# A change to a kernel

A Trainium2 kernel in Tile. Each change is traced through the code before it is run; then its result is given, and at the end why.

## The inputs

From the reference program:

~~~python
D_MODEL = 1024
BATCH = 1
SEQ = 128
DEPTH = 2
DEC_BATCH = 1
DEC_SEQ = 1024
PAST_LEN = 128
GRID_W = 64
EPS = 1e-6
N_BRANCH = 3
BRANCH_DIM = 512
CONV_DIM = BRANCH_DIM
CONV_K = 3
N_HEADS = 8
QK_NOPE = 64
QK_ROPE = 32
V_HEAD = 64
Q_LORA = 384
KV_LORA = 256
MLA_LATENT = KV_LORA + QK_ROPE
MLA_V_WIDTH = N_HEADS * V_HEAD
ROPE_THETA = 10000.0
Q_BLOCK = 128
POOL_WINDOWS = (2, 4, 8, 16)
N_POOL = 4
POOL_GROUP = 128
POOL_DIM = N_POOL * POOL_GROUP
SPLIT_SIZES = (CONV_DIM, CONV_DIM, CONV_DIM, CONV_DIM, Q_LORA, MLA_LATENT, MLA_V_WIDTH, POOL_DIM, POOL_DIM, N_BRANCH * D_MODEL)
W_IN_COLS = sum(SPLIT_SIZES)
kernel_name = 'hybrid_diffusion_conv_mla_pool_step'
_drawn_inputs = setup_inputs
def setup_inputs(seed: int = 0) -> dict:
    key = jax.random.key(seed)
    ks = jax.random.split(key, 24)
    def nrm(k, shape, s):
        return jax.random.normal(k, shape, jnp.float32) * s
    def gain(k, shape):
        return 1.0 + 0.1 * jax.random.normal(k, shape, jnp.float32)
    return {
        'x_prompt': nrm(ks[0], (BATCH, SEQ, D_MODEL), 1.0),
        'x_sample': nrm(ks[1], (DEC_BATCH, DEC_SEQ, D_MODEL), 1.0),
        'cache_mla_latent': nrm(ks[2], (DEC_BATCH, DEPTH, PAST_LEN, MLA_LATENT), 1.0),
        'c': nrm(ks[3], (DEC_BATCH, D_MODEL), 1.0),
        'c_ctx': nrm(ks[4], (D_MODEL,), 1.0),
        'w_mod': nrm(ks[5], (DEPTH, D_MODEL, 3 * D_MODEL), 0.5 * D_MODEL ** -0.5),
        'b_mod': nrm(ks[6], (DEPTH, 3 * D_MODEL), 0.02),
        'g_pre': gain(ks[7], (DEPTH, D_MODEL)),
        'g_post': gain(ks[8], (DEPTH, D_MODEL)),
        'w_in': nrm(ks[9], (DEPTH, D_MODEL, W_IN_COLS), D_MODEL ** -0.5),
        'conv_w': nrm(ks[10], (DEPTH, CONV_K, CONV_DIM), CONV_K ** -0.5),
        'conv_b': nrm(ks[11], (DEPTH, CONV_DIM), 0.01),
        'g_q': gain(ks[12], (DEPTH, Q_LORA)),
        'w_uq': nrm(ks[13], (DEPTH, Q_LORA, N_HEADS * (QK_NOPE + QK_ROPE)), Q_LORA ** -0.5),
        'g_kv': gain(ks[14], (DEPTH, KV_LORA)),
        'w_ukv': nrm(ks[15], (DEPTH, KV_LORA, N_HEADS * (QK_NOPE + V_HEAD)), KV_LORA ** -0.5),
        'pool_w': nrm(ks[16], (DEPTH, N_POOL, POOL_GROUP, POOL_GROUP), POOL_GROUP ** -0.5),
        'pool_scale': gain(ks[17], (DEPTH, POOL_DIM)),
        'w_branch': nrm(ks[18], (DEPTH, N_BRANCH, BRANCH_DIM, D_MODEL), BRANCH_DIM ** -0.5),
        'w_o': nrm(ks[19], (DEPTH, D_MODEL, D_MODEL), D_MODEL ** -0.5),
    }
def setup_inputs(seed=0):
    import zlib
    import numpy as np
    out = dict(_drawn_inputs(seed))
    spreads = {}
    factors = {'cache_mla_latent': 8.0, 'conv_b': 22.133, 'g_q': 8.0}
    for name, (base, spread) in spreads.items():
        noise = np.random.default_rng([zlib.crc32(name.encode()), seed]).standard_normal(out[name].shape)
        drawn = base * np.exp(spread * noise) if base else spread * noise
        out[name] = __import__('jax').numpy.asarray(drawn.astype(out[name].dtype))
    for name, factor in factors.items():
        out[name] = (out[name] * factor).astype(out[name].dtype)
    return out
~~~

## The kernel

This version passes the check below. Parts that the changes do not touch are left out, as marked.

~~~python
from collections import deque
from contextlib import ExitStack
import numpy as np
import concourse.bass as bass
import concourse.tile as tile
from concourse import mybir
from concourse._compat import with_exitstack
F32 = mybir.dt.float32
F32R = mybir.dt.float32r
AF = mybir.ActivationFunctionType
ALU = mybir.AluOpType
AX = mybir.AxisListType
L = 2
DM = 1024
EPS = 1e-6
SM_SCALE = 96.0 ** -0.5
WINDOWS = (2, 4, 8, 16)
NS = 44
NH = 12
POOL_SUBS = (3, 6, 9, 12)
MS, ME = 1, 11
SW = 1040
EARLY = (0, 1, 2, 3, 4, 5, 6, 7, 25)
V_GPRE, V_GPOST, V_BMOD, V_CW, V_CB, V_GQ, V_GKV, V_PSC, V_END = 0, 8, 16, 40, 52, 56, 59, 61, 65
@with_exitstack
def hybrid_step_kernel(ctx: ExitStack, tc: tile.TileContext, I, O):
    nc = tc.nc
    pe, act, dve, pool, sp = nc.tensor, nc.scalar, nc.vector, nc.gpsimd, nc.sync
    const = ctx.enter_context(tc.tile_pool(name="const", bufs=1))
    cpool = ctx.enter_context(tc.tile_pool(name="cols", bufs=8))
    spool = ctx.enter_context(tc.tile_pool(name="slots", bufs=NS))
    hpool = ctx.enter_context(tc.tile_pool(name="halves", bufs=NH))
    ppool = ctx.enter_context(tc.tile_pool(name="psum", bufs=8, space=bass.MemoryType.PSUM))
    dpool = ctx.enter_context(tc.tile_pool(name="dram", bufs=1, space=bass.MemoryType.DRAM))
    cnt = [0]
    def nm(p):
        cnt[0] += 1
        return f"{p}{cnt[0]}"
    def S(dt=F32):
        return spool.tile([128, SW], dt, tag="s", name=nm("s"))
    def H(dt=F32):
        return hpool.tile([128, 512], dt, tag="h", name=nm("h"))
    def PS():
        return ppool.tile([128, 512], F32, tag="p", name=nm("p"))
    def C(n=16):
        return cpool.tile([128, n], F32, tag="c", name=nm("c"), padded_shape=[128, 24])
    def f(ap):
        return ap.bitcast(F32)
    def a_copy(out, in_):
        act.copy(out=out, in_=in_)
    table = [None]
    def a_fn(out, in_, func, scale=1.0, bias=0.0):
        if func in (AF.Exp, AF.Ln):
            if table[0] != "e":
                act.preload_act_table_set("natural_log_exp_and_others")
            table[0] = "e"
        elif func in (AF.Silu, AF.Sigmoid):
            table[0] = func
        act.activation(out=out, in_=in_, func=func, scale=scale, bias=bias)
    def p_copy(out, in_):
        pool.tensor_scalar(out=out, in0=in_, scalar1=1.0, scalar2=0.0, op0=ALU.mult, op1=ALU.add)
    def d_copy(out, in_):
        dve.tensor_copy(out=out, in_=in_)
    def tt(eng, out, in0, in1, op):
        eng.tensor_tensor(out=out, in0=in0, in1=in1, op=op)
    def sub(out, in0, in1, eng=None):
        tt(eng or dve, out, in0, in1, ALU.subtract)
    def mul(out, in0, in1, eng=None):
        tt(eng or dve, out, in0, in1, ALU.mult)
    def add(out, in0, in1, eng=None):
        tt(eng or dve, out, in0, in1, ALU.add)
    def stt(out, in0, scalar, in1, op0, op1):
        dve.scalar_tensor_tensor(out=out, in0=in0, scalar=scalar, in1=in1, op0=op0, op1=op1)
    def ts(out, in0, s1, s2, op0=ALU.mult, op1=ALU.add, eng=None):
        (eng or dve).tensor_scalar(out=out, in0=in0, scalar1=s1, scalar2=s2, op0=op0, op1=op1)
    def mm(out, lhsT, rhs, start, stop):
        pe.matmul(out=out, lhsT=lhsT, rhs=rhs, start=start, stop=stop)
    def mm3(out, a, b, start, stop):
        mm(out, a[0], b[0], start, False)
        mm(out, a[1], b[0], False, False)
        mm(out, a[0], b[1], False, stop)
    late = deque()
    now = [0]
    def put(out, in_, wait=3):
        late.append((now[0] + wait, out, in_))
    def step():
        now[0] += 1
        while late and late[0][0] <= now[0]:
            _, out, in_ = late.popleft()
            sp.dma_start(out=out, in_=in_)
    def flush():
        while late:
            _, out, in_ = late.popleft()
            sp.dma_start(out=out, in_=in_)
    bg = deque()
    def spawn(gen):
        bg.append(gen)
        return gen
    def tick():
        step()
        for g in list(bg):
            if next(g, "end") == "end":
                bg.remove(g)
    def adv(g, n):
        for _ in range(n):
            next(g, None)
    def finish(*gens):
        for g in gens:
            for _ in g:
                pass
            if g in bg:
                bg.remove(g)
# ... lines 113 to 119 left out
    def w_add(key, ap):
        wspec.append((key, ap))
    def w_load():
        i = wdma[0]
        if i >= wlim[0]:
            return
        n = wspec[i][1].shape[1]
        st = S()
        sp.dma_start(out=st[:, 0:n], in_=wspec[i][1])
        wstage[i] = st
        wdma[0] += 1
    def pump(n=1):
        for _ in range(n):
# ... lines 133 to 138 left out
            n_ = ap.shape[1]
            st = wstage.pop(i)
            hi, lo = S(F32R), S(F32R)
            if i % 3 == 1:
                a_copy(hi[:, 0:n_], st[:, 0:n_])
            else:
                p_copy(hi[:, 0:n_], st[:, 0:n_])
            sub(lo[:, 0:n_], st[:, 0:n_], f(hi[:, 0:n_]))
            wtile[key] = (hi, lo)
            wspl[0] += 1
    lead = [6]
    freed = [0]
    def fill():
        while wspl[0] - freed[0] < lead[0] and wspl[0] < wlim[0]:
            pump(1)
    def rel(n=1):
        freed[0] += n
        fill()
    def w_get(key):
        while key not in wtile:
            pump(1)
        return wtile[key]
    class WG:
        def __init__(self, name, ntiles, kn, ncols, ktot):
            self.keys = [name + (i,) for i in range(ntiles)]
            self.kn, self.ncols, self.ktot = kn, ncols, ktot
        def get(self, k, c0, c1):
            hi, lo = w_get(self.keys[k // self.kn])
            o = (k % self.kn) * self.ncols
            return hi[:, o + c0:o + c1], lo[:, o + c0:o + c1]
    GROUPS = {}
    for l in range(L):
        def reg(name, src, ntiles, kn, ncols, ktot, l=l):
            g = WG((l,) + name, ntiles, kn, ncols, ktot)
            for i in range(ntiles):
                w_add(g.keys[i], src(i))
            GROUPS[(l,) + name] = g
        def rbr(n, g, l=l):
            reg(("br", n, g), lambda i: I["w_br"][l, n, g, i], 2, 2, 512, 4)
# ... lines 178 to 184 left out
        for g in range(2):
            reg(("wo", g), lambda i: I["w_o"][l, g, i], 4, 2, 512, 8)
        wend.append(len(wspec))
    d_part = dpool.tile([8, 2, 128, 512], F32, name="d_part")
    d_gate = dpool.tile([3, 8, 2, 128, 512], F32, name="d_gate")
    d_bz = dpool.tile([4, 2, 128, 512], F32, name="d_bz")
    d_bzp = dpool.tile([128, 512], F32, name="d_bzp")
    d_partp = dpool.tile([2, 128, 512], F32, name="d_partp")
    d_gatep = dpool.tile([3, 128, 1024], F32, name="d_gatep")
    d_t = dpool.tile([4, 2, 128, 512], F32, name="d_t")
    d_zb = dpool.tile([4, 2, 128, 512], F32, name="d_zb")
    d_ya = dpool.tile([2, 4, 128, 1024], F32, name="d_ya")
    d_yc = dpool.tile([2, 4, 128, 1024], F32, name="d_yc")
    d_u = dpool.tile([4, 2, 128, 512], F32, name="d_u")
    d_z = dpool.tile([4, 2, 128, 512], F32, name="d_z")
    d_kvq = dpool.tile([6, 2, 128, 512], F32, name="d_kvq")
    d_tzp = dpool.tile([128, 1024], F32, name="d_tzp")
    d_uzp = dpool.tile([128, 1024], F32, name="d_uzp")
    d_kvqp = dpool.tile([128, 768], F32, name="d_kvqp")
    d_p1 = dpool.tile([len(EARLY), 128, 512], F32, name="d_p1")
    d_gp = dpool.tile([L, 2, 128, 512], F32, name="d_gp")
    d_x = dpool.tile([2, 4, 128, 1024], F32, name="d_x")
    d_xp = dpool.tile([128, 1024], F32, name="d_xp")
    ident = const.tile([128, 128], F32, name="ident")
    ones = const.tile([128, 128], F32, name="ones")
    invc = const.tile([128, 64], F32, name="invc")
    sel = const.tile([128, 129], F32, name="sel")
    vec = [const.tile([128, V_END], F32, name=f"vec{l}") for l in range(L)]
    cols = [[const.tile([128, 24], F32, name=f"cols{l}_{s}") for s in range(2)] for l in range(L)]
    c32 = const.tile([128, 8, 32], F32, name="c32")
    def A_(l, s, k):
        return cols[l][s][:, k:k + 1]
    def B_(l, s, k):
        return cols[l][s][:, 8 + k:9 + k]
    def G_(l, s, k):
        return cols[l][s][:, 16 + k:17 + k]
    def v_(l, o, k):
        return vec[l][:, o + k:o + k + 1]
    def mod_k(ps, k, w):
        g = 32 * (k % 4)
        mm(ps[g:g + 32, :], c32[:, k, :], w, k < 4, k >= 4)
    def mod_rows(ps):
        rows = H()
        a_copy(rows, ps)
        return rows
    def mod_cols(l, j, rows):
# ... lines 231 to 251 left out
        if j >= 4:
# ... lines 253 to 263 left out
            mul(br, br, gr)
            put(d_gp[l, g], br)
    def mod_bg(todo):
        for l, j in todo:
# ... lines 268 to 280 left out
    def rstd(ps, n, w=512):
        a, r, t = H(), H(), H()
        ts(a[:, 0:w], ps, 1.0 / n, EPS)
        a_fn(t[:, 0:w], a[:, 0:w], AF.Ln)
        a_fn(r[:, 0:w], t[:, 0:w], AF.Exp, scale=-0.5)
        mul(t[:, 0:w], a[:, 0:w], r[:, 0:w])
        stt(t[:, 0:w], t[:, 0:w], -0.5, r[:, 0:w], ALU.mult, ALU.mult)
        stt(r[:, 0:w], t[:, 0:w], 1.5, r[:, 0:w], ALU.add, ALU.mult)
        return r
    def rstd_col(s, n, eng=None):
        c = C(4)
        a, t, r = c[:, 0:1], c[:, 1:2], c[:, 2:3]
        ts(a, s, 1.0 / n, EPS, eng=eng)
        a_fn(t, a, AF.Ln)
        a_fn(r, t, AF.Exp, scale=-0.5)
        mul(t, a, r, eng=eng)
        mul(t, t, r, eng=eng)
        ts(t, t, -0.5, 1.5, eng=eng)
        mul(r, r, t, eng=eng)
        return r
    def bsum(h):
        ps = PS()
        mm(ps, ones, h, True, True)
        return ps
    def sq_acc(acc, src, first, eng=None):
        if first:
            acc = S()
            a_fn(acc[:, 0:1024], src[:, 0:1024], AF.Square)
            return acc
        q = S()
        a_fn(q[:, 0:1024], src[:, 0:1024], AF.Square)
        add(acc[:, 0:1024], acc[:, 0:1024], q[:, 0:1024], eng=eng)
        return acc
    def fold(acc):
        h = H()
        add(h, acc[:, 0:512], acc[:, 512:1024])
        return h
    X = {}
    hf = {}
    def hn_f32(l, c, kp, x, r, on_pool=False):
        if c == 0:
# ... lines 322 to 324 left out
            k, o = 2 * kp + j, slice(512 * j, 512 * j + 512)
            stt(x[:, o], x[:, o], A_(l, 1, k), r, ALU.mult, ALU.mult)
            if c == 0:
                a_fn(hi[:, o], x[:, o], AF.Identity, bias=B_(l, 1, k))
        for j in range(2):
            k, o = 2 * kp + j, slice(512 * j, 512 * j + 512)
            if c == 0 or on_pool:
                ts(x[:, o], x[:, o], 1.0, B_(l, 1, k), eng=pool)
            else:
                a_fn(x[:, o], x[:, o], AF.Identity, bias=B_(l, 1, k))
        if c == 0:
            sub(lo[:, 0:1024], x[:, 0:1024], f(hi[:, 0:1024]))
        hf[c, kp] = x
    def hn_first(l, c, xt, kps):
        for kp in kps:
            hi, lo = S(F32R), S(F32R)
            X[f"{1 + kp // 2}1"][kp % 2] = (hi, lo)
            for j in range(2):
                k, o = 2 * kp + j, 512 * j
                x = xt[kp][:, o:o + 512]
                a_fn(hi[:, o:o + 512], x, AF.Identity, scale=A_(l, 1, k), bias=B_(l, 1, k))
                ts(x, x, A_(l, 1, k), B_(l, 1, k), eng=pool)
                sub(lo[:, o:o + 512], x, f(hi[:, o:o + 512]))
            hf[c, kp] = xt[kp]
    def x_new():
        for n in ("11", "21", "22", "T1", "T2", "T3", "T4"):
            X[n] = [None, None]
    def t_gen():
        n = slice(0, 1024)
        def put(name, j, x):
            hi, lo = S(F32R), S(F32R)
            a_copy(hi[:, n], x[:, n])
            sub(lo[:, n], x[:, n], f(hi[:, n]))
            X[name][j] = (hi, lo)
        t1, t2 = [S(), S()], [S(), S()]
        b11, b21, b12, b22 = ([hf[c, 2 * h + j] for j in range(2)] for c in range(2) for h in range(2))
        for j in range(2):
            sub(t1[j][:, n], b12[j][:, n], b11[j][:, n])
            sub(t2[j][:, n], b22[j][:, n], t1[j][:, n])
        for j in range(2):
            sub(b21[j][:, n], b21[j][:, n], t2[j][:, n], eng=pool)
        for j in range(2):
            put("T2", j, t2[j])
        yield
        for j in range(2):
            sub(b12[j][:, n], b22[j][:, n], b12[j][:, n], eng=pool)
        for j in range(2):
            put("T1", j, t1[j])
        yield
        for j in range(2):
            put("T3", j, b12[j])
        yield
        for j in range(2):
            put("22", j, b22[j])
        yield
        for j in range(2):
            put("T4", j, b21[j])
    hnp = {}
    def hnp_gen(l, xp, gaps=2):
        q, c = S(), C(1)
        act.activation(out=q[:, 0:1024], in_=xp[:, 0:1024], func=AF.Square, accum_out=c)
        r = rstd_col(c, DM, pool)
        ts(xp[:, 0:1024], xp[:, 0:1024], r, 0.0, eng=pool)
        for _ in range(gaps):
            yield
        hi, lo = S(F32R), S(F32R)
        hnp["t"] = (hi, lo)
        for g in range(2):
            pt = PS()
            for i in range(4):
                k = 4 * g + i
                pe.transpose(out=pt[:, 128 * i:128 * i + 128], in_=xp[:, 128 * k:128 * k + 128], identity=ident)
            e = H()
            for i in range(4):
                k, o = 4 * g + i, 128 * (4 * g + i)
                ts(e[:, 128 * i:128 * i + 128], pt[:, 128 * i:128 * i + 128], A_(l, 0, k), B_(l, 0, k))
            a_copy(hi[:, 512 * g:512 * g + 512], e)
            sub(lo[:, 512 * g:512 * g + 512], e, f(hi[:, 512 * g:512 * g + 512]))
    def hnp_get(k):
        hi, lo = hnp["t"]
        return hi[:, 128 * k:128 * k + 128], lo[:, 128 * k:128 * k + 128]
    def prod_m(G, m, src, c, ps=None, k0=0, k1=None):
        ps = ps or PS()
        for k in range(k0, k1 or G.ktot):
            mm3(ps, G.get(k, 128 * m, 128 * m + 128), src(c, k), k == 0, k == G.ktot - 1)
        return ps
    def prod_k(G, src, c, nm_, last=True):
        pss = [PS() for _ in range(nm_)]
        for t in range(len(G.keys)):
            for m in range(nm_):
                for k in range(t * G.kn, min(G.ktot, (t + 1) * G.kn)):
                    mm3(pss[m], G.get(k, 128 * m, 128 * m + 128), src(c, k), k == 0, k == G.ktot - 1)
                if m < nm_ - 1:
                    tick()
            if last:
                rel()
            tick()
        return pss
    def prod_p(G, srcp, mid=None):
        ps = PS()
        for k in range(G.ktot):
            if mid and k == 2:
                mid()
            a, w = srcp(k), G.get(k, 0, G.ncols)
            o = ps[:, 0:G.ncols]
            mm(o, a[0], w[0], k == 0, False)
            mm(o, a[0], w[1], False, False)
            mm(o, a[1], w[0], False, k == G.ktot - 1)
        return ps
    class Pair:
        def __init__(self, l, p, kind):
            self.l, self.p, self.kind = l, p, kind
            self.gen = self.prep()
        def prep(self):
# ... lines 439 to 449 left out
            def part(x, j):
                return x[:, 0:1024].rearrange("p (i j c)->p i j c", i=4, j=2)[:, :, j, :]
            def split_(x, j=None, on_act=True):
                hi, lo = S(F32R), S(F32R)
                x, h, w = (t[:, 0:1024] if j is None else part(t, j) for t in (x, hi, lo))
                (a_copy if on_act else p_copy)(h, x)
                sub(w, x, f(h))
                return hi, lo
            if self.kind != "early":
                s = [S(), S()]
                add(part(s[0], 0), part(raw[0], 1), part(raw[1], 1), eng=pool)
                sub(part(s[0], 1), part(raw[0], 0), part(raw[0], 1), eng=pool)
                yield
                sub(part(s[1], 0), part(s[0], 0), part(raw[0], 0))
                sub(part(s[1], 1), part(raw[1], 0), part(s[1], 0))
                yield
            self.w = [None, None]
            if self.kind != "late":
                self.w[0] = split_(raw[0])
                yield
            if self.kind != "early":
                self.s = [None, None]
                for i in (1, 0):
                    self.s[i] = split_(s[i], on_act=i == 1)
                    yield
            self.w[1] = split_(raw[1], 1 if self.kind == "late" else None)
        def load_p1(self):
            self.p1 = H()
            sp.dma_start(out=self.p1, in_=d_p1[EARLY.index(self.p)])
        def prod(self, w, half, name):
            ps = PS()
            for i in range(4):
                o, q = 256 * i + 128 * half, slice(512 * (i % 2), 512 * (i % 2) + 512)
                hi, lo = X[name][i // 2]
                mm3(ps, (w[0][:, o:o + 128], w[1][:, o:o + 128]), (hi[:, q], lo[:, q]), i == 0, i == 3)
            return ps
        def prompt(self):
            ps = PS()
            for k in range(8):
                a, o = hnp_get(k), 256 * (k % 4)
                w = [t[:, o:o + 256] for t in self.w[k // 4]]
                mm(ps[:, 0:256], a[0], w[0], k == 0, False)
                mm(ps[:, 0:256], a[0], w[1], False, False)
                mm(ps[:, 0:256], a[1], w[0], False, k == 7)
            return ps[:, 0:256]
    preps = deque()
    def ahead(cur, n):
        step()
        i = 0
        for u in list(preps):
            if u is cur:
                continue
            if i >= n:
                return
            i += 1
            if next(u.gen, "end") != "end":
                return
    def ready(u):
        for _ in u.gen:
            pass
        if u in preps:
            preps.remove(u)
    def early(l, units, epis, mid, pend):
        for b in range(0, len(units), 3):
            us = units[b:b + 3]
            for u in us:
                ready(u)
            p1 = []
            for u in us:
                h = H()
                a_copy(h, u.prod(u.w[0], 0, "11"))
                act.dma_start(out=d_p1[EARLY.index(u.p)], in_=h)
                p1.append(h)
                if mid:
                    next(mid, None)
                ahead(None, 3)
                if u is us[1]:
                    tick()
            for u, h in zip(us, p1):
                v = H()
                add(v, u.prod(u.w[1], 0, "21"), h)
                epis[u.p][0](0, 0, v)
                ahead(None, 3)
                if u is not us[1]:
                    tick()
            finish(*pend)
            for u in us:
                epis[u.p][1](u.prompt())
                ahead(None, 3)
                tick()
            mid, pend = None, ()
    def run(l, u, epi, nxt=None, hooks=()):
        hooks = list(hooks)
        def after(t=False):
            ahead(u, 1)
            if hooks:
                hooks.pop(0)()
            if t:
                tick()
        ready(u)
        if nxt and nxt.kind == "late":
            nxt.load_p1()
        if u.kind == "full":
            p = H()
            a_copy(p, u.prod(u.w[0], 0, "11"))
            after()
            v = H()
            add(v, u.prod(u.w[1], 0, "21"), p)
            epi[0](0, 0, v)
            after()
            epi[1](u.prompt())
            after(True)
        else:
            p = u.p1
        add(p, u.prod(u.s[1], 0, "T2"), p)
        after()
        p5 = u.prod(u.s[0], 0, "T1")
        v = H()
        add(v, p5, p)
        after(True)
        add(p, u.prod(u.s[0], 1, "T3"), p)
        w = H()
        add(w, p5, p)
        epi[0](1, 1, w)
        after()
        add(v, u.prod(u.s[1], 1, "22"), v)
        epi[0](0, 1, v)
        after(True)
        add(p, u.prod(u.w[1], 1, "T4"), p)
        epi[0](1, 0, p)
        after(True)
        for h in hooks:
            h()
    def keep(dst, dstp, func):
        def epi(j, c, x):
            if func:
                a_fn(x, x, func)
            if func:
                act.dma_start(out=dst(j, c), in_=x)
            else:
                put(dst(j, c), x)
        def epip(ps):
            h = H()
            if func:
                a_fn(h[:, 0:256], ps, func)
            else:
                a_copy(h[:, 0:256], ps)
            act.dma_start(out=dstp, in_=h[:, 0:256])
        return epi, epip
    def keep_uz(g):
        def epi(j, c, x):
            if j:
                a_fn(x, x, AF.Silu)
            if j:
                act.dma_start(out=d_z[g, c], in_=x)
            else:
                put(d_u[g, c], x)
        def epip(ps):
            h = H()
            a_copy(h[:, 0:128], ps[:, 0:128])
            a_fn(h[:, 128:256], ps[:, 128:256], AF.Silu)
            act.dma_start(out=d_uzp[:, 256 * g:256 * g + 256], in_=h[:, 0:256])
        return epi, epip
    def keep_prod(dst, dstp, func):
        got = {}
        def epi(j, c, x):
            if j == 0 and func:
                a_fn(x, x, func)
            if c not in got:
                got[c] = x
                return
            y = got.pop(c)
            mul(x, x, y, eng=pool)
            put(dst[c], x)
        def epip(ps):
            h = H()
            if func:
                a_fn(h[:, 0:128], ps[:, 0:128], func)
            else:
                a_copy(h[:, 0:128], ps[:, 0:128])
            mul(h[:, 128:256], ps[:, 128:256], h[:, 0:128])
            put(dstp, h[:, 128:256])
        return epi, epip
    def pairs(l):
# ... lines 634 to 649 left out
    SOURCE = [(g, h) for g in (4, 5, 9, 10, 0, 1, 2, 3) for h in range(2)]
    SOURCE += [(11, 0), (11, 1), (12, 0)] + [(g, h) for g in (6, 7, 8) for h in range(2)]
    SOURCE += [(12, 1), (13, 0), (13, 1), (14, 0)]
    ORDER = list(range(8, 16)) + list(range(19, 23)) + [16, 17, 18, 23, 24, 26, 27, 28]
    def units_of(l):
        e = [Pair(l, p, "early") for p in EARLY]
        preps.extend(e)
        return e
    def in_phase(l, e, mid, pend):
        epis = pairs(l)
        u = [Pair(l, p, "full") for p in ORDER] + [Pair(l, p, "late") for p in EARLY]
        preps.extend(u)
        early(l, e, epis, mid, pend)
        if l == 0:
            spawn(gmod)
        finish(*[g for g in pend])
        ya, yp, ypc = [], S(F32R), []
        def load_ya(m):
            ya.append((S(F32R), S(F32R)))
            for i in range(2):
                pool.dma_start(out=ya[m][i][:, 0:1024], in_=d_ya[i, m])
        def first_w():
            wlim[0] = wend[l]
            lead[0] = 3
            fill()
        g1 = g2 = None
        for i, x in enumerate(u):
            last = x is u[-1]
            hooks = []
            if last:
                finish(g1)
                flush()
                hooks = [first_w] + [lambda m=m: load_ya(m) for m in range(4)]
            run(l, x, epis[x.p], None if last else u[i + 1], hooks)
# ... lines 684 to 687 left out
            if x.p == 28:
                ypc.append(S(F32R))
                g2 = spawn(p_conv(l, yp, ypc[0]))
        finish(g2)
        return ya, yp, ypc[0]
    def conv_gen(l):
        n = 1024
        flush()
        for m in range(4):
            t, v = S(), S()
# ... lines 698 to 712 left out
            split(hi[:, 0:n], lo[:, 0:n], v[:, 0:n])
            put(d_ya[0, m], f(hi[:, 0:n]))
            put(d_ya[1, m], f(lo[:, 0:n]))
            yield
        flush()
        yield from s_pool(l)
    def p_conv(l, yp, ypc):
        tz = S()
        sp.dma_start(out=tz[:, 0:1024], in_=d_tzp)
        for _ in range(3):
# ... lines 723 to 740 left out
    def split(hi, lo, src, hi32=None):
        a_copy(hi, src)
        sub(lo, src, f(hi) if hi32 is None else hi32)
    def yp_get(yp):
        return lambda k: (yp[:, 128 * k:128 * k + 128], yp[:, 512 + 128 * k:640 + 128 * k])
    def y_get(y):
        return lambda c, k: (y[k][0][:, 512 * c:512 * c + 512], y[k][1][:, 512 * c:512 * c + 512])
    def merge(l, n, y, yp, first, hooks=()):
        hooks = list(hooks)
        todo = [(g, c, m) for g in range(2) for c in range(2) for m in range(4)]
        got = deque()
        def fetch():
            if not todo:
                return
            g, c, m = todo.pop(0)
            t = S()
            sp.dma_start(out=t[:, 0:512], in_=d_gate[n, 4 * g + m, c])
            if not first:
                sp.dma_start(out=t[:, 512:1024], in_=d_part[4 * g + m, c])
            got.append((t, d_part[4 * g + m, c]))
        def out(ps):
            t, dst = got.popleft()
            x = t[:, 0:512]
            mul(x, ps, x)
            if not first:
                add(x, x, t[:, 512:1024], eng=pool)
            put(dst, x)
            fetch()
        fetch(), fetch(), fetch()
        for g in range(2):
            B = GROUPS[l, "br", n, g]
            t = S()
            sp.dma_start(out=t[:, 0:512], in_=d_gatep[n][:, 512 * g:512 * g + 512])
            if not first:
                sp.dma_start(out=t[:, 512:1024], in_=d_partp[g])
            for m in range(4):
                out(prod_m(B, m, y_get(y), 0))
                if hooks:
                    hooks.pop(0)()
                tick()
            ps = prod_p(B, yp_get(yp))
            x = t[:, 0:512]
            mul(x, ps, x)
            if not first:
                add(x, x, t[:, 512:1024], eng=pool)
            put(d_partp[g], x)
            tick()
            pss = prod_k(B, y_get(y), 1, 4)
            for m in range(4):
                out(pss[m])
        flush()
# ... lines 792 to 806 left out
    def pooled(u, gi, n, tiles):
        d, o = window_sum(u, gi, n, tiles)
        means(d, o, u, gi, n)
        return o
    def means(d, o, u, gi, n):
        w = WINDOWS[gi]
        stt(o[:, 0:n], d[:, 8:8 + n], 1.0 / w, u[:, 8:8 + n], ALU.mult, ALU.subtract)
        h = w // 2
        mul(o[:, 0:h], d[:, 8:8 + h], invc[:, 16 * gi:16 * gi + h])
        sub(o[:, 0:h], o[:, 0:h], u[:, 8:8 + h])
        if h > 1:
            e = h - 1
            mul(o[:, n - e:n], d[:, 8 + n - e:8 + n], invc[:, 16 * gi + 8:16 * gi + 8 + e])
            sub(o[:, n - e:n], o[:, n - e:n], u[:, 8 + n - e:8 + n])
    PW = {}
    def s_pool(l):
        raw, pw = H(), (H(F32R), H(F32R))
        sp.dma_start(out=raw, in_=I["pool_w"][l])
        PW[l] = pw
        for gi in range(4):
# ... lines 827 to 848 left out
            for c in range(2):
# ... lines 850 to 854 left out
                split(yh, yl, e)
                put(d_yc[0, gi][:, a], f(yh))
                put(d_yc[1, gi][:, a], f(yl))
                yield
    def p_pool(l, yp):
        uz = S()
        sp.dma_start(out=uz[:, 0:1024], in_=d_uzp)
        for _ in range(3):
# ... lines 863 to 896 left out
    def kvq_post(l):
        R = {"ckv": [(S(F32R), S(F32R)) for _ in range(2)], "pp": S(F32R), "qn": {}}
# ... lines 899 to 904 left out
        def past():
            pk = H()
            sp.dma_start(out=pk[:, 0:256], in_=I["past"][l])
            for r0 in (0, 64):
                sp.dma_start(out=krpast[r0:r0 + 32, 0:128], in_=I["past_r"][l])
            yield
            split(pp[:, 0, :, 128:256], pp[:, 1, :, 128:256], pk[:, 0:256].rearrange("p (k t)->p k t", k=2))
        def rope(c):
            o = 512 * c
            x, t, u = H(), H(), H()
            sp.dma_start(out=x, in_=d_kvq[2, c])
            sp.dma_start(out=t, in_=I["cosT"][:, o:o + 512])
            sp.dma_start(out=u, in_=I["sinT"][:, o:o + 512])
            yield
            yield
            for r0 in (0, 64):
                mul(kr[c][r0:r0 + 32, :], x[r0:r0 + 32, :], t[r0:r0 + 32, :])
                mul(t[r0:r0 + 32, :], x[r0 + 32:r0 + 64, :], u[r0 + 32:r0 + 64, :])
                add(kr[c][r0:r0 + 32, :], kr[c][r0:r0 + 32, :], t[r0:r0 + 32, :], eng=pool)
        def norm(blocks, n, gain, outs):
            xs = [S() for _ in blocks]
            for x, b in zip(xs, blocks):
                for c in range(2):
                    sp.dma_start(out=x[:, 512 * c:512 * c + 512], in_=d_kvq[b, c])
            yield
            yield
            acc = S()
            a_fn(acc[:, 0:1024], xs[0][:, 0:1024], AF.Square)
            for x in xs[1:]:
                q = S()
                a_fn(q[:, 0:1024], x[:, 0:1024], AF.Square)
                add(acc[:, 0:1024], acc[:, 0:1024], q[:, 0:1024])
            for _ in range(4):
                yield
            pss = [bsum(acc[:, 512 * c:512 * c + 512]) for c in range(2)]
            yield
            for c in range(2):
                o = slice(512 * c, 512 * c + 512)
                r = rstd(pss[c], n)
                yield
                for k, x in enumerate(xs):
                    stt(x[:, o], x[:, o], v_(l, gain, k), r, ALU.mult, ALU.mult)
                yield
            for k, x in enumerate(xs):
                hi, lo = outs[k]
                split(hi[:, 0:1024], lo[:, 0:1024], x[:, 0:1024])
                yield
        def kv_lat():
            yield from norm((0, 1), 256, V_GKV, R["ckv"])
            for c in range(2):
                yield from rope(c)
        def q_lat():
            for k in range(3):
                R["qn"][k] = (S(F32R), S(F32R))
            yield from norm((3, 4, 5), 384, V_GQ, R["qn"])
        def p_kv():
# ... lines 961 to 981 left out
            R["krp"] = h
            put(O["state_c"][l], h[:, 0:256])
            split(pp[:, 0, :, 0:128], pp[:, 1, :, 0:128], h[:, 0:256].rearrange("p (k t)->p k t", k=2))
            yield
# ... lines 986 to 1001 left out
            split(qp[:, 0:384], qp[:, 384:768], t[:, 0:384])
        R["first"], R["second"] = kv_lat(), [p_kv(), q_lat()]
        spawn(past())
        spawn(R["first"])
        return R
    def mid_phase(l, ya, ypa, ypc):
        lead[0] = 4
        fill()
        R = kvq_post(l)
        yc = []
        def load_yc(m):
            yc.append((S(F32R), S(F32R)))
            for i in range(2):
                pool.dma_start(out=yc[m][i][:, 0:1024], in_=d_yc[i, m])
        merge(l, 0, ya, ypa, True, [lambda: None] * 4 + [lambda m=m: load_yc(m) for m in range(4)])
        finish(R["first"])
        for g in R["second"]:
            spawn(g)
        merge(l, 2, yc, ypc, False)
        finish(*R["second"])
        lead[0] = 0
        return R
    def produce(l, R):
        A = {}
        cs = [S(), S()]
        for i, name in enumerate(("cosT", "sinT")):
            sp.dma_start(out=cs[i][:, 0:1024], in_=I[name])
        Gr, Gn, Gk, Gv = (GROUPS[l, n] for n in ("uqr", "uqn", "ukk", "ukv"))
        def qn(c, k):
            hi, lo = R["qn"][k]
            return hi[:, 512 * c:512 * c + 512], lo[:, 512 * c:512 * c + 512]
        def qp(k):
            t = R["qp"]
            return t[:, 128 * k:128 * k + 128], t[:, 384 + 128 * k:512 + 128 * k]
# ... lines 1036 to 1048 left out
        A["qa"] = qa
        pool.memset(qa[:, 0:1024], 0.0)
        qav = qa[:, 0:1024].rearrange("p (a e x)->p a e x", a=4, e=2)
        ps = prod_p(Gr, qp)
        psv = ps[:, 0:256].rearrange("p (a e x)->p a e x", a=4, e=2)
        a_copy(qav[:, :, 0, 64:96], psv[:, :, 0, :])
        a_copy(qav[:, :, 1, 0:32], psv[:, :, 1, :])
        rel(1)
        ps = prod_p(Gn, qp)
        psv = ps.rearrange("p (a e x)->p a e x", a=4, e=2)
        a_copy(qav[:, :, 0, 0:64], psv[:, :, 0, :])
        a_copy(qav[:, :, 1, 64:128], psv[:, :, 1, :])
        perm = H()
        sp.dma_start(out=perm[:, 0:128], in_=I["perm"])
        for b in range(2):
            raw, rot = raws[b], S()
            mul(rot[:, 0:1024], raw[:, 0:1024], cs[0][:, 0:1024], eng=pool)
            for c in range(2):
                ps = PS()
                o = 512 * c
                mm(ps, perm[:, 0:128], raw[:, o:o + 512], True, True)
                t = H()
                mul(t, ps, cs[1][:, o:o + 512])
                add(rot[:, o:o + 512], rot[:, o:o + 512], t)
            for i in range(4):
                h = 4 * b + i
# ... lines 1075 to 1085 left out
        def ck(c, k):
            hi, lo = ckv[k]
            return hi[:, 512 * c:512 * c + 512], lo[:, 512 * c:512 * c + 512]
# ... lines 1089 to 1095 left out
        for h in range(8):
            r0 = 0 if h % 2 else 64
            o = 128 * h
            a_copy(kth[r0:r0 + 32, o:o + 128], kr[r0:r0 + 32, :])
            sub(ktl[r0:r0 + 32, o:o + 128], kr[r0:r0 + 32, :], f(kth[r0:r0 + 32, o:o + 128]))
        for p in range(4):
            ps = PS()
# ... lines 1103 to 1105 left out
            for e in range(2):
                r, o = 64 * e, 128 * (2 * p + e)
                a_copy(kth[r:r + 64, o:o + 128], ps[r:r + 64, 0:128])
                sub(ktl[r:r + 64, o:o + 128], ps[r:r + 64, 0:128], f(kth[r:r + 64, o:o + 128]))
        def k_own(p):
            for c in range(2):
                ps = prod_m(Gk, p, ck, c)
                a_copy(k32[p][:, 512 * c:512 * c + 512], ps)
# ... lines 1114 to 1132 left out
        def v_prod(get):
            ps = PS()
            for k in range(2):
                a, w = get(k), Gv.get(k, 0, 512)
                mm(ps, a[0], w[0], k == 0, False)
                mm(ps, a[0], w[1], False, False)
                mm(ps, a[1], w[0], False, k == 1)
            return ps
# ... lines 1141 to 1160 left out
        sp.dma_start(out=bzt, in_=d_bzp)
# ... lines 1162 to 1211 left out
        kp, kpl = H(F32R), H(F32R)
# ... lines 1213 to 1230 left out
        def load_set(h):
            e, p = h % 2, h // 2
            q, (qh, ql), (kh, kl) = A["q32"][h], qs[e], ks[e]
            r = slice(64 * e, 64 * e + 64)
            p_copy(kh[r, 0:1024], A["k32"][p][r, 0:1024])
            p_copy(qh[:, 0:1024], q[:, 0:1024])
            p_copy(kpv[r, e, 0, :], A["kpast"][r, 128 * p:128 * p + 128])
            p_copy(kpv[r, e, 1, :], A["k32"][p][r, 0:128])
            sub(kl[r, 0:1024], A["k32"][p][r, 0:1024], f(kh[r, 0:1024]), eng=pool)
            sub(kplv[r, e, :], A["kpast"][r, 128 * p:128 * p + 128], f(kpv[r, e, 0, :]), eng=pool)
            sub(ql[:, 0:1024], q[:, 0:1024], f(qh[:, 0:1024]), eng=pool)
        def key(h, kt, lo):
            if kt == 0:
                return kplv[:, h % 2, :] if lo else kpv[:, h % 2, 0, :]
            return ks[h % 2][lo][:, 128 * (kt - 1):128 * kt]
# ... lines 1246 to 1282 left out
    def attention(l, R, A):
# ... lines 1284 to 1307 left out
        LAG = 3
        pq, acc, ND = deque(), {}, {}
        def pv():
# ... lines 1311 to 1324 left out
            N, D = ND[p]
# ... lines 1326 to 1373 left out
    def last_merge(l, yb, ypb, ngen):
        mg = {(c, kp): (S(F32R), S(F32R)) for c in range(2) for kp in range(4)}
        B = [GROUPS[l, "br", 1, g] for g in range(2)]
        def fetch(c, m):
            gt, old = H(), H()
            sp.dma_start(out=gt, in_=d_gate[1, m, c])
            sp.dma_start(out=old, in_=d_part[m, c])
            return gt, old
        def out(c, m, ps, fo):
            gt, old = fo
            mul(gt, ps, gt)
            add(gt, gt, old)
            hi, lo = mg[c, m // 2]
            o = 512 * (m % 2)
            split(hi[:, o:o + 512], lo[:, o:o + 512], gt)
        mp = S()
        def prompt_part(g):
            gt, old = H(), H()
            sp.dma_start(out=gt, in_=d_gatep[1][:, 512 * g:512 * g + 512])
            sp.dma_start(out=old, in_=d_partp[g])
            ps = prod_p(B[g], yp_get(ypb))
            mul(gt, ps, gt)
            add(mp[:, 512 * g:512 * g + 512], gt, old)
# ... lines 1397 to 1418 left out
    def x_src(l, c, kp):
        return I["xT"][c, kp] if l == 0 else d_x[c, kp]
    def out_group(l, c, mg, g, O_, pumps=(), pre=None):
        G = GROUPS[l, "wo", g]
        def get(_, k):
            hi, lo = mg[c, k // 2]
            o = 512 * (k % 2)
            return hi[:, o:o + 512], lo[:, o:o + 512]
# ... lines 1427 to 1445 left out
    def load_x(l, c, kps=range(4)):
        xs = []
        for kp in kps:
            x = S()
            sp.dma_start(out=x[:, 0:1024], in_=x_src(l, c, kp))
            xs.append(x)
        return xs
# ... lines 1453 to 1462 left out
        for i, kp in enumerate(kps):
# ... lines 1464 to 1482 left out
        for i, kp in enumerate(kps):
# ... lines 1484 to 1490 left out
        for i, kp in enumerate((0, 1, 2, 3)):
# ... lines 1492 to 1512 left out
    def out_phase(l, mg, pt):
        get = lambda k: (pt[0][:, 128 * k:128 * k + 128], pt[1][:, 128 * k:128 * k + 128])
        A, B = {}, {}
# ... lines 1516 to 1521 left out
        sp.dma_start(out=xp[:, 0:1024], in_=I["xp"] if l == 0 else d_xp)
        gps = [gp[:, 0:512], gp[:, 512:1024]]
        for g in range(2):
            sp.dma_start(out=gps[g], in_=d_gp[l, g])
        def prompt(g, mid=None):
            ps = prod_p(GROUPS[l, "wo", g], get, mid)
            c, q = C(1), H()
            act.activation(out=q, in_=ps, func=AF.Square, accum_out=c)
            mul(out[:, 512 * g:512 * g + 512], ps, gps[g])
            cs.append(c)
            freed[0] += 4
# ... lines 1533 to 1540 left out
        gB = spawn(post_chunk(l, 1, B, True))
# ... lines 1542 to 1549 left out
        gP = out_prompt(l, xp, gps, out, cs)
# ... lines 1551 to 1557 left out
    with tc.manual_schedule():
        csil = C(16).rearrange("p (k s)->p k s", s=2)
        sp.dma_start(out=csil, in_=I["cT"])
        xt, mst = {}, {}
        order = (0, 2, 1, 3)
        def load_x0(c):
            xt[c] = [S() for _ in range(4)]
            for kp in range(4):
                sp.dma_start(out=xt[c][kp][:, 0:1024], in_=I["xT"][c, kp])
        def load_mod(j):
            mst[j] = [S() for _ in range(4)]
            for kp in range(4):
                sp.dma_start(out=mst[j][kp][:, 0:1024], in_=I["w_mod"][0, j, kp])
        load_x0(0)
        sp.dma_start(out=sel, in_=I["sel"])
        sp.dma_start(out=vec[0], in_=I["vec"][0])
        load_mod(0)
        load_mod(2)
        units = units_of(0)
# ... lines 1577 to 1582 left out
        sp.dma_start(out=xp[:, 0:1024], in_=I["xp"])
        sp.dma_start(out=ident, in_=I["ident"])
        load_x0(1)
        sp.dma_start(out=vec[1], in_=I["vec"][1])
        sp.dma_start(out=invc, in_=I["invc"])
# ... lines 1588 to 1590 left out
        def norm_x(c):
            acc = None
            for kp in range(4):
                acc = sq_acc(acc, xt[c][kp], kp == 0)
            return fold(acc)
        def mod0(j):
            ps = PS()
            for k in range(8):
                mod_k(ps, k, mst[j][k // 2][:, 512 * (k % 2):512 * (k % 2) + 512])
            return mod_rows(ps)
        def mid():
            rows = mod0(1)
            yield
            finish(mod_cols(0, 1, rows))
            rows = mod0(3)
            yield
            finish(mod_cols(0, 3, rows))
            hn_first(0, 0, xt[0], (2, 3))
            next(gP)
            next(gB)
        def first_b():
            h = norm_x(1)
            yield
            yield
            r = rstd(bsum(h), DM)
            yield
            for kp in range(4):
                hn_f32(0, 1, kp, xt[1][kp], r, kp % 2)
                if kp == 1:
                    yield
            yield
            yield from t_gen()
        r = rstd(bsum(norm_x(0)), DM)
        for kp in range(4):
# ... lines 1625 to 1631 left out
        gP, gB = spawn(hnp_gen(0, xp)), spawn(first_b())
        gmod = mod_bg([(0, 4), (0, 5)] + [(l, j) for l in range(1, L) for j in range(6)])
        pend = (gP, gB)
        for l in range(L):
            R = mid_phase(l, *in_phase(l, units, None if l else mid(), pend))
            A = produce(l, R)
# ... lines 1638 to 1643 left out
def _layout(x):
    f32 = np.float32
    def ktile(w, kn):
        K, N = w.shape
        return np.ascontiguousarray(w.reshape(K // (128 * kn), kn, 128, N).transpose(0, 2, 1, 3)).reshape(-1, 128, kn * N)
    def colv(v):
        return v.reshape(-1, 128).T
# ... lines 1651 to 1665 left out
    def blk(o, i):
        return slice(o + 128 * i, o + 128 * i + 128)
# ... lines 1668 to 1673 left out
    for _ in range(2):
# ... lines 1675 to 1702 left out
    a["cosT"] = np.ascontiguousarray(np.tile(c32, (4, 1)))
    a["sinT"] = np.ascontiguousarray(np.tile(s32, (4, 1)))
# ... lines 1705 to 1722 left out
_OUTS = {"yT": (2, 4, 128, 1024), "yp": (128, 1024), "state_r": (L, 128, 32), "state_c": (L, 128, 256)}
def kernel(**inputs):
# ... lines 1725 to 1728 left out
    I = {k: nc.dram_tensor(f"in_{k}_dram", v.shape, mybir.dt.from_np(v.dtype), kind="ExternalInput").ap()
         for k, v in arrays.items()}
    O = {k: nc.dram_tensor(f"out_{k}_dram", s, F32, kind="ExternalOutput").ap() for k, s in _OUTS.items()}
# ... lines 1732 to 1741 left out
~~~

## The check

Each version is built for the chip and then run in the instruction-level simulator with its race detector on. The run must end, and the outputs must be finite and agree with the reference within bounds. A version can fail by a data race, a semaphore race, a deadlock, NaN or inf, wrong values, a read of memory that it has not written, or a refusal by the build. The simulator fills memory that was never written with NaN and refuses most reads of bytes that still belong to an earlier tile. Tile gives a tile its slot at its first write; tiles of one tag take their slots in the order in which the code first writes them, while other ready work may be reordered; a deadlock over slots is found when the kernel is built. The race detector takes semaphore waits and drains, with what follows from them, as order. Queue order serves between TensorE's matmuls and transposes, except in the row-tile case below; on another engine it does not order a compute instruction's write after an earlier compute instruction's read, whatever the distance. It also counts as data races, when nothing orders them, two engines on one PSUM bank and 32-partition quadrant, reads included; two matmuls from different row tiles of one tiling mode into one bank and quadrant; and two Pool instructions in which different Q7 cores both read or both write the same 16 partitions, the cores being counted from each operand's start partition. A wait on an engine's compute instruction covers its earlier compute instructions. Most reads of SBUF or PSUM bytes last written under another tensor's name are refused, padding included.

## Change 1, to the kernel above

~~~diff
--- before.py
+++ after.py
@@ -202,6 +202,7 @@
     d_uzp = dpool.tile([128, 1024], F32, name="d_uzp")
     d_kvqp = dpool.tile([128, 768], F32, name="d_kvqp")
     d_p1 = dpool.tile([len(EARLY), 128, 512], F32, name="d_p1")
+    d_hf = dpool.tile([4, 128, 1024], F32, name="d_hf")
     d_gp = dpool.tile([L, 2, 128, 512], F32, name="d_gp")
     d_x = dpool.tile([2, 4, 128, 1024], F32, name="d_x")
     d_xp = dpool.tile([128, 1024], F32, name="d_xp")
@@ -334,6 +335,9 @@
                 a_fn(x[:, o], x[:, o], AF.Identity, bias=B_(l, 1, k))
         if c == 0:
             sub(lo[:, 0:1024], x[:, 0:1024], f(hi[:, 0:1024]))
+            put(d_hf[kp], x[:, 0:1024])
+            hf.pop((0, kp), None)
+            return
         hf[c, kp] = x
     def hn_first(l, c, xt, kps):
         for kp in kps:
@@ -351,34 +355,44 @@
             X[n] = [None, None]
     def t_gen():
         n = slice(0, 1024)
-        def put(name, j, x):
+        def put_(name, j, x):
             hi, lo = S(F32R), S(F32R)
             a_copy(hi[:, n], x[:, n])
             sub(lo[:, n], x[:, n], f(hi[:, n]))
             X[name][j] = (hi, lo)
+        def old(kp):
+            if (0, kp) in hf:
+                return hf[0, kp]
+            x = S()
+            sp.dma_start(out=x[:, n], in_=d_hf[kp])
+            return x
+        b11, b21 = [old(0), old(1)], [old(2), old(3)]
+        b12, b22 = ([hf[1, 2 * h + j] for j in range(2)] for h in range(2))
         t1, t2 = [S(), S()], [S(), S()]
-        b11, b21, b12, b22 = ([hf[c, 2 * h + j] for j in range(2)] for c in range(2) for h in range(2))
         for j in range(2):
             sub(t1[j][:, n], b12[j][:, n], b11[j][:, n])
+        yield
+        for j in range(2):
             sub(t2[j][:, n], b22[j][:, n], t1[j][:, n])
+        yield
         for j in range(2):
-            sub(b21[j][:, n], b21[j][:, n], t2[j][:, n], eng=pool)
-        for j in range(2):
-            put("T2", j, t2[j])
+            put_("T2", j, t2[j])
         yield
         for j in range(2):
             sub(b12[j][:, n], b22[j][:, n], b12[j][:, n], eng=pool)
         for j in range(2):
-            put("T1", j, t1[j])
-        yield
+            put_("T1", j, t1[j])
+            yield
         for j in range(2):
-            put("T3", j, b12[j])
-        yield
+            sub(b21[j][:, n], b21[j][:, n], t2[j][:, n], eng=pool)
         for j in range(2):
-            put("22", j, b22[j])
-        yield
+            put_("T3", j, b12[j])
+            yield
         for j in range(2):
-            put("T4", j, b21[j])
+            put_("22", j, b22[j])
+            yield
+        for j in range(2):
+            put_("T4", j, b21[j])
     hnp = {}
     def hnp_gen(l, xp, gaps=2):
         q, c = S(), C(1)
@@ -423,7 +437,7 @@
     def prod_p(G, srcp, mid=None):
         ps = PS()
         for k in range(G.ktot):
-            if mid and k == 2:
+            if mid and k == G.ktot - 1:
                 mid()
             a, w = srcp(k), G.get(k, 0, G.ncols)
             o = ps[:, 0:G.ncols]
@@ -493,8 +507,11 @@
                 mm(ps[:, 0:256], a[1], w[0], False, k == 7)
             return ps[:, 0:256]
     preps = deque()
-    def ahead(cur, n):
+    def ahead(cur, n, steps=1):
         step()
+        for _ in range(steps):
+            ahead1(cur, n)
+    def ahead1(cur, n):
         i = 0
         for u in list(preps):
             if u is cur:
@@ -510,6 +527,7 @@
         if u in preps:
             preps.remove(u)
     def early(l, units, epis, mid, pend):
+        gP, gB = pend
         for b in range(0, len(units), 3):
             us = units[b:b + 3]
             for u in us:
@@ -532,16 +550,16 @@
                 ahead(None, 3)
                 if u is not us[1]:
                     tick()
-            finish(*pend)
+            finish(gP)
             for u in us:
                 epis[u.p][1](u.prompt())
                 ahead(None, 3)
                 tick()
-            mid, pend = None, ()
+            mid = None
     def run(l, u, epi, nxt=None, hooks=()):
         hooks = list(hooks)
         def after(t=False):
-            ahead(u, 1)
+            ahead(u, 2, 1 if u.kind == "full" else 2)
             if hooks:
                 hooks.pop(0)()
             if t:
@@ -662,7 +680,8 @@
         early(l, e, epis, mid, pend)
         if l == 0:
             spawn(gmod)
-        finish(*[g for g in pend])
+        finish(*pend)
+        flush()
         ya, yp, ypc = [], S(F32R), []
         def load_ya(m):
             ya.append((S(F32R), S(F32R)))
@@ -934,7 +953,7 @@
                 q = S()
                 a_fn(q[:, 0:1024], x[:, 0:1024], AF.Square)
                 add(acc[:, 0:1024], acc[:, 0:1024], q[:, 0:1024])
-            for _ in range(4):
+            for _ in range(6):
                 yield
             pss = [bsum(acc[:, 512 * c:512 * c + 512]) for c in range(2)]
             yield
@@ -1017,6 +1036,8 @@
         finish(R["first"])
         for g in R["second"]:
             spawn(g)
+        R["perm"] = H()
+        sp.dma_start(out=R["perm"][:, 0:128], in_=I["perm"])
         merge(l, 2, yc, ypc, False)
         finish(*R["second"])
         lead[0] = 0
@@ -1058,8 +1079,7 @@
         psv = ps.rearrange("p (a e x)->p a e x", a=4, e=2)
         a_copy(qav[:, :, 0, 0:64], psv[:, :, 0, :])
         a_copy(qav[:, :, 1, 64:128], psv[:, :, 1, :])
-        perm = H()
-        sp.dma_start(out=perm[:, 0:128], in_=I["perm"])
+        perm = R["perm"]
         for b in range(2):
             raw, rot = raws[b], S()
             mul(rot[:, 0:1024], raw[:, 0:1024], cs[0][:, 0:1024], eng=pool)
~~~

### Trace

1. Hunks in order.
- New DRAM tile `d_hf` [4,128,1024] in `dpool`.
- `hn_f32`, c == 0: `put(d_hf[kp], x[:, 0:1024])`, pops `hf[0, kp]`, returns without storing x in `hf`.
- `t_gen`: `put` renamed `put_`; new `old(kp)` loads `d_hf[kp]` into a fresh tag "s" tile when `hf` lacks it; more yields; the `b21` subtraction moves later.
- `prod_p`: `mid()` fires at k == ktot-1, not k == 2.
- `ahead` gains `steps`, body moved to `ahead1`.
- `early`: unpacks `gP, gB`; finishes only `gP` in the loop.
- `run.after`: lookahead 2 units, 1 or 2 steps; more tag "s" tiles live.
- `in_phase`: `finish(*pend)`, then a new `flush()`.
- `norm`: 6 yields, not 4.
- `mid_phase`/`produce`: `perm` (tag "h", 12 slots) is loaded before `merge(l, 2, ...)` and held to `produce`.

2. Who writes `d_hf`, and when? `put` does only `late.append((now[0] + wait, out, in_))` with wait 3. The DMA is traced in `step()` once `late[0][0] <= now[0]`, or in `flush()`. The only writer of `d_hf` is this deferred put. Tile's dependencies come from trace order, so a load traced before the store has no writer to wait on.

3. Layer 0. Chunk 0 goes through `hn_first(0, 0, xt[0], (2, 3))` in `mid`, which ends with `hf[c, kp] = xt[kp]`; kp 0,1 are handled in lines left out, most plausibly the same way. `first_b` calls `hn_f32(0, 1, ...)`, c = 1, which stores `hf[1, kp]`. In `old`, `(0, kp) in hf` then holds and no load is traced. `first_b` reaches `t_gen` on its sixth `next` (yields: 2 after `norm_x`, 1 after `rstd`, 1 at kp == 1, 1 after the loop). In batch b = 0 there is one tick in the first loop, `next(gB)` in `mid` at the third unit, two ticks in the second loop. `hf[0,2]`, `hf[0,3]` are set at the third unit, before that. Layer 0 never reads `d_hf`.

4. Layer 1. The callers of `hn_f32(1, 0, kp, ...)` and of `t_gen` sit in `post_chunk`/`out_phase`, which are left out. Printed: `gB = spawn(post_chunk(l, 1, B, True))`, the chunk 1 generator, which needs `hf[1, *]` before `t_gen`. Chunk 0 must be normalised before `early`, since `u.prod(u.w[0], 0, "11")` and `"21"` read `X` pairs that `hn_f32` fills at c == 0. Is there a gap of three `step()` calls between the last `put(d_hf[kp])` and `old(kp)`? If chunk 0 is completed before gB starts, gB's own stages (sum of squares, `rstd`, four `hn_f32`) are spread over ticks and each tick steps once; `ahead` steps too. The printed lines do not give the count, and nothing printed shows the gap under 3. The pop removes the stale layer-0 entries, so layer 1 cannot use the layer-0 tiles. The source `x` of the put is not written after the `sub(lo, x, hi)`, so the stored value is the finished one.

5. Values in `t_gen`. Old: t1 = b12 − b11, t2 = b22 − t1, b21 −= t2, b12 = b22 − b12. New: the same four, with `b21 −= t2` later. `put_("T2")` only reads t2; nothing rewrites t2, b21 or b22 in between. `b12` is overwritten after t1 is formed from it. The index map is kept: old b11 = hf[0,0..1], b21 = hf[0,2..3], b12 = hf[1,0..1], b22 = hf[1,2..3]. Arithmetic is unchanged.

6. `early` without finishing gB. The early units use "11", "21" and `hnp` only; `finish(gP)` precedes `u.prompt()`, and a second `finish(gP)` on an exhausted generator is empty. "T1".."T4" and "22" are first read in `run`, after `finish(*pend)`. All `X` entries exist by then.

7. `prod_p` mid. `mid()` now runs between k = 6 and k = 7 of the "wo" group (ktot 8). Its body is left out; any PSUM it takes comes from `PS()`, a separate bank, so `ps`'s written-bits are untouched. The accumulation flags `k == 0`, `k == G.ktot - 1` stand as before.

8. Slot pressure, tag "s", NS = 44. What is live when `t_gen` ends: X "11" and "21" 8 tiles, T1–T4 and "22" 20 tiles, total 28. During gB's tail: b11 dies after t1, t1 after T1, t2 after the b21 subtraction. Near `put_("T3")`: X 8 + T2 4 + T1 4 + T3 growing 4, plus b12 2, b22 2, b21 2, about 26. Now this overlaps `early` batches: three current early units at 4 tiles each (12) and up to three prefetched units at 2 raw to 4 split tiles each (up to 12). 26 + 12 + 12 = 50 would exceed 44. Does it deadlock? In the old code the whole of `t_gen` finished inside b = 0, and batches 1 and 2 then ran with all 28 X tiles plus the same 24 unit tiles, 52 by the same count. That code passes with 44, so the count alone does not decide it. The new peak, with X filling later, lies at or under the old one in `early`. In layer 1 the four c = 0 tiles are released after the store, which lowers pressure until `old` reloads them.

9. Slot pressure in `run`. 28 X tiles + `yp` 1. A "full" unit holds w 4 + s 4 = 8 after prep, raw 2 and s 2 in passing. Full runs call `after` 8 times at one stage each; prep has about 7 stages after its left-out head, so the second unit gains at most its raw loads: 29 + 8 + 8..10 + 2 = 47 at the worst reading, with w[0] freed after `prompt`. Late units hold 6; two steps times 5 calls fill one unit and part of the next, while `conv_gen` tiles are live. A slot wait deadlocks only when the holders' releases wait, directly or through other engines, pools or data, for the waiter or for work behind it. This is tight, and the head of `prep` and `conv_gen` are left out, so the sum cannot be closed exactly.

10. `perm`. One of 12 "h" slots held through `merge(l, 2)`, where `p_kv` and `q_lat` run; `rstd` takes 3, `merge` itself uses S tiles. The first write is the DMA of `[:, 0:128]`, and the matmul reads only `perm[:, 0:128]`. Room remains. The six yields only delay `bsum`; `finish` drains the rest.

11. Weighing. No printed line gives a certain fault. Possible ones, in order: a slot deadlock on tag "s" from the deeper lookahead (step 9), found at build; then a load of `d_hf[kp]` traced before its deferred store (step 4). The riskiest new access is `sp.dma_start(out=x[:, n], in_=d_hf[kp])`; it is closed by `step()` issuing the store three steps after `put`, ahead of chunk 1's `t_gen`, with Tile then ordering load after store. The forecast is a pass, with deadlock the main alternative.

Verdict before the run: it passes the check (chance of passing: 57 in 100).

### Result

The version deadlocked.

~~~text
DeadlockException: Deadlock detected!
Tile s311_1636 (needed by I-1638, InstTensorTensor from kernel.py::65) is waiting for a slot of tag 's' of pool 'slots' (bufs=44); all of that tag's slots are held by s108_475, s109_476, s148_715, s149_716, s150_719, s151_720, s162_772, s163_773, s174_824, s175_825, s180_862, s181_863, s184_894, s185_895, s188_926, s189_927, s198_972, s199_973, s206_1015, s207_1016, s208_1019, s209_1020, s281_1458, s282_1459, s285_1478, s286_1479, s288_1498, s289_1499, s292_1522, s293_1523, s297_1543, s300_1563, s301_1564, s306_1616, s307_1617, s310_1635, s52_261, s53_262, s54_269, s55_270, s96_428, s97_429, s [cut]
Tile p334_1753 (needed by I-1754, InstMatmult from kernel.py::77) is waiting for a slot of tag 'p' of pool 'psum' (bufs=8); all of that tag's slots are held by p308_1620, p312_1639, p316_1659, p319_1678, p320_1683, p325_1695, p327_1712, p331_1734.
If the tiles on a line above must be live at the same time, raise bufs= for their tag or give some of them another tag.
  line 1752, in kernel: with tile.TileContext(nc) as tc:
~~~

## Trying a fix

Step 9 found this fault: the lookahead in `run` overfills tag "s". By the order of names, 28 `X` tiles, s108/s109 (likely `hnp["t"]`), the finished next full unit s281 to s293 (8) and a second one (s297, s300, s301, s306, s307, s310) make 44, the cut list presumably ending in two `X` tiles. The subtraction waiting for s311 stops VectorE, so PSUM fills before p334. `ahead(u, 2, ...)` admits that second unit; the window must be one.

~~~diff
--- before.py
+++ after.py
@@ -560,5 +560,5 @@
         hooks = list(hooks)
         def after(t=False):
-            ahead(u, 2, 1 if u.kind == "full" else 2)
+            ahead(u, 1, 1 if u.kind == "full" else 2)
             if hooks:
                 hooks.pop(0)()
~~~

With one unit of lookahead, 30 standing tiles and the next unit's 8 make 38 while the current unit drains, the window that passed before. The two steps for late units stay and only prepare that one unit sooner. The main risk is layer 1: `finish(gP)` leaves `gB` running beside units already prepared, and if the left-out `post_chunk` yields often, `t_gen` with its reloaded tiles could exceed 44 slots. The load of `d_hf` before its store is a smaller risk. A pass is more likely than not. Chance of passing: 66 in 100.

The patched version passed the check.

The run confirms that with `ahead(u, 1, ...)` slots suffice through both layers, so `d_hf`, the unfinished `gB` and the two late steps passed with it. It does not show the roles of the held tiles, which the try partly inferred past left-out lines, nor prove any hunk alone; the patched version was not run on a chip. The patch cures the fault and gives up preparing a second unit ahead in `run`, for late units too.

## Why change 1 failed

Slots of a tag go out in first-write order, a rule that comes from the check, and a holder is freed only after its last access. Here the first release is likely the next unit's `w[0]`, last read in `u.prompt()`, whose product needs a PSUM slot that VectorE frees behind the waiting subtraction.

Before the change, `ahead(u, 1)` in `run` gave that second unit no stage until the next unit's own run began, and at most two before its `prompt` was traced.

On a chip. The build stops while the instructions are being ordered, so no program exists and nothing reaches a chip.

The trace in hindsight. Step 9 named the place, reached 47 against 44 (its own terms, 29 + 8 + 8..10 + 2, give 47 to 49), then left it: "the sum cannot be closed exactly". Three points were unchecked.
- "28 X tiles + `yp` 1" omits the pair in `hnp["t"] = (hi, lo)`, read by every `prompt`. It also counts `yp`, which has no slot before its first write. The resident count is 30; step 8 omits the pair too.
- "the second unit gains at most its raw loads" treats each run as a fresh start. `ahead1` moves on to the second unit once the first returns "end", so lead from `early` and spare calls carries over. The exact lead depends on the left-out head of `prep`, but in `run` only n = 2 lets it reach a second unit: the failing split needs 30 + 8 + 7 = 45.
- No step followed the release to see whether it stood behind the waiting write.

Step 11 ranked this deadlock first and still forecast a pass. Its second worry, the `d_hf` load, did not come true in the patched version.

To carry over. When a change deepens a prefetch into a shared pool tag, count resident tiles plus every prefetched unit at its furthest allowed stage. If that exceeds `bufs`, follow the first release through the other pools and engines to see whether it stands behind the waiting write.
